# A change to a kernel

A Trainium2 kernel in raw Bass. Each change is traced through the code before it is run; then its result is given, and at the end why.

## The inputs

From the reference program:

~~~python
D_MODEL = 2048
BATCH = 1
SEQ = 256
DEPTH = 1
HEAD_DIM = 128
N_HEADS_A = 4
N_HEADS_B = 4
N_HEADS_D = 4
DIFF_DIM = HEAD_DIM // 2
CONV_CH = 512
CONV_K = 3
IDX_HEADS = 4
IDX_DIM = 64
TOPK_MAX = 256
MIX_W = 512
N_BRANCH = 4
D_FF = 4 * D_MODEL
N_BUCKETS = 32
MAX_DIST = 128
Q_BLOCK = 128
EPS = 1e-6
NEG = -1e30
IDX_SCALE = (IDX_DIM ** -0.5) * (IDX_HEADS ** -0.5)
IN_SIZES = (
    N_HEADS_A * HEAD_DIM, N_HEADS_A * HEAD_DIM, N_HEADS_A * HEAD_DIM,
    IDX_HEADS * IDX_DIM, IDX_DIM, IDX_HEADS,
    N_HEADS_B * HEAD_DIM, N_HEADS_B * HEAD_DIM, N_HEADS_B * HEAD_DIM,
    CONV_CH, CONV_CH, CONV_CH,
    N_HEADS_D * HEAD_DIM, N_HEADS_D * HEAD_DIM, N_HEADS_D * HEAD_DIM,
    N_HEADS_D,
)
D_IN = sum(IN_SIZES)
kernel_name = "hybrid_gated_dsa_diff_conv_fox"
_drawn_inputs = setup_inputs
def setup_inputs(seed: int = 0) -> dict:
    key = jax.random.key(seed)
    ks = jax.random.split(key, 24)
    n = lambda k, shape, s: jax.random.normal(k, shape, jnp.float32) * s
    D = D_MODEL
    return {
        "x": n(ks[0], (BATCH, SEQ, D), 1.0),
        "c": n(ks[1], (BATCH, D), 1.0),
        "w_ada": n(ks[2], (DEPTH, D, 6 * D), 0.5 * D ** -0.5),
        "b_ada": n(ks[3], (DEPTH, 6 * D), 0.02),
        "g_norm1": 1.0 + n(ks[4], (DEPTH, D), 0.05),
        "w_in": n(ks[5], (DEPTH, D, D_IN), D ** -0.5),
        "b_f": 2.0 + n(ks[6], (DEPTH, N_HEADS_D), 0.1),
        "conv_w": n(ks[7], (DEPTH, CONV_K, CONV_CH), CONV_K ** -0.5),
        "lam": n(ks[8], (DEPTH, 4, DIFF_DIM), 0.1),
        "g_subln": 1.0 + n(ks[9], (DEPTH, HEAD_DIM), 0.05),
        "rel_bias": n(ks[10], (N_BUCKETS, N_HEADS_A + N_HEADS_B), 0.5),
        "w_gate": n(ks[11], (DEPTH, D, N_BRANCH * D), D ** -0.5),
        "b_gate": n(ks[12], (DEPTH, N_BRANCH * D), 0.02),
        "w_branch": n(ks[13], (DEPTH, N_BRANCH, MIX_W, D), MIX_W ** -0.5),
        "w_o": n(ks[14], (DEPTH, D, D), D ** -0.5),
        "g_norm2": 1.0 + n(ks[15], (DEPTH, D), 0.05),
        "w_ff1": n(ks[16], (DEPTH, D, D_FF), D ** -0.5),
        "w_ff2": n(ks[17], (DEPTH, D_FF, D), D_FF ** -0.5),
        "g_final": 1.0 + n(ks[18], (D,), 0.05),
    }
def setup_inputs(seed=0):
    import zlib
    import numpy as np
    out = dict(_drawn_inputs(seed))
    spreads = {}
    factors = {'b_f': 64.0, 'lam': 4.81, 'g_subln': 7.835, 'b_gate': 8.0, 'g_norm2': 3.254}
    for name, (base, spread) in spreads.items():
        noise = np.random.default_rng([zlib.crc32(name.encode()), seed]).standard_normal(out[name].shape)
        drawn = base * np.exp(spread * noise) if base else spread * noise
        out[name] = __import__('jax').numpy.asarray(drawn.astype(out[name].dtype))
    for name, factor in factors.items():
        out[name] = (out[name] * factor).astype(out[name].dtype)
    return out
~~~

## The kernel

This version passes the check below. Parts that the changes do not touch are left out, as marked.

~~~python
import math
from contextlib import ExitStack
import concourse.bass as bass
from concourse import mybir
F32 = mybir.dt.float32
F32R = mybir.dt.float32r
ALU = mybir.AluOpType
ACT = mybir.ActivationFunctionType
AX_X = mybir.AxisListType.X
P = 128
D = 2048
SEQ = 256
NT = SEQ // P
KT = D // P
NB = 512
DB = D // NB
HD = 128
NH = 4
DD = HD // 2
IDX_DIM = 64
# ... lines 21 to 26 left out
IDX_SCALE = (IDX_DIM ** -0.5) * (NH ** -0.5)
LAM_INIT = 0.8 - 0.6 * math.exp(0.0)
LOG_COLS = P + SEQ
RING = 4
CK = 2
UC = KT // CK
BC = NH // CK
ADA_UNITS = 2 * DB
WIN_UNITS = 13
GATE_UNITS = 2 * 4 * DB
MIXERS = (2, 0, 1, 3)
G_WIN = ADA_UNITS * UC
G_GATE = G_WIN + WIN_UNITS * UC
G_WO = G_GATE + 4 * DB * (UC + BC)
G_FF = G_WO + DB * UC
CHUNKS = G_FF + 32 * UC
V_WIN = ADA_UNITS
V_GATE = V_WIN + WIN_UNITS
V_WO = V_GATE + GATE_UNITS
V_FF = V_WO + DB
FF_GROUPS = 4
MOD_W = 2 * NB
# ... lines 49 to 56 stand in the diff
MISC, QA, KA, VA, QB, KB, VB, BG, CG, XIN = range(10)
QD, KD, VD = QA, KA, VA
IK0 = 4 * IDX_DIM
IW0 = IK0 + IDX_DIM
# ... lines 61 to 83 left out
def build(nc, stream, mod_stream, bias_rows, x_in, c_cols, conv_cols, lam, g_subln, tab, b_f, bada_cols, g_norm1, g_norm2, g_final, out):
    base = (nc.sbuf_base + 31) // 32 * 32
    K = 1024
    def at(name, off, shape, dt=F32):
        return nc.alloc_sbuf_tensor_at(name, shape, dt, offset=base + int(off))
    raw = at("raw", 0, [P, RING, CK * NB])
    w_hi = at("w_hi", 16 * K, [P, RING, CK * NB], F32R)
    w_lo = at("w_lo", 32 * K, [P, RING, CK * NB], F32R)
    act_hi = at("act_hi", 48 * K, [P, KT, SEQ], F32R)
    act_lo = at("act_lo", 64 * K, [P, KT, SEQ], F32R)
    sq_junk = at("sq_junk", 48 * K, [P, D])
    Z = 80 * K
    ident = at("ident", Z, [P, P])
    triones = at("triones", Z + 512, [P, SEQ])
    so = [Z + 1536]
    def small(name, shape):
        n = 1
        for s in shape[1:]:
            n *= s
        t = at(name, (so[0] + 31) // 32 * 32, shape)
        so[0] = (so[0] + 31) // 32 * 32 + 4 * n
        return t
    gsub = small("gsub", [P, HD])
    convw = small("convw", [P, NH, 3])
    bf = small("bf", [P, NH])
    nlam = small("nlam", [P, 1])
    ss = small("ss", [P, 2])
    rstd = small("rstd", [P, 2])
    iws = small("iws", [P, NT, NH])
    lsig = small("lsig", [P, NT, NH])
    lsig2 = small("lsig2", [P, NT, NH])
    Ftok = small("Ftok", [P, NT, NH])
    nmax = small("nmax", [P, 2, NT, NH])
    esum = small("esum", [P, 2, NT, NH])
# ... lines 118 to 123 stand in the diff
    zt = at("zt", Z + 7 * K, [P, 2, NT, NB])
    x1 = at("x1", Z + 15 * K, [P, NT, D])
    sh1 = at("sh1", Z + 31 * K, [P, D])
    gs1 = at("gs1", Z + 39 * K, [P, D])
    cb_hi = at("cb_hi", Z + 47 * K, [P, KT, P], F32R)
    cb_lo = at("cb_lo", Z + 55 * K, [P, KT, P], F32R)
# ... lines 130 to 135 left out
    cc = at("cc", Z + 90.5 * K, [P, 3, KT])
    mirror = at("mirror", Z + 115 * K, [P, P])
    proj = at("proj", Z + 15 * K, [P, 10, NT, NB])
# ... lines 139 to 143 left out
    pr = at("pr", Z + 107 * K, [P, NH, LOG_COLS])
    pr2 = at("pr2", Z + 113 * K, [P, NH, LOG_COLS])
    iqT = at("iqT", Z + 113 * K, [IDX_DIM, NH + 1, SEQ])
# ... lines 147 to 149 left out
    bada = at("bada", Z + 125 * K, [P, 4 * KT])
    modc = at("modc", Z + 125.25 * K, [P, 4 * KT])
    modr = at("modr", Z + 125.5 * K, [KT, P])
# ... lines 153 to 155 left out
    acc = zt[:, 1].rearrange("p t n -> p (t n)")
# ... lines 157 to 159 left out
    gt1b = at("gt1b", Z + 31 * K, [P, D])
# ... lines 161 to 166 left out
    h2 = at("h2", Z + 43 * K, [P, NT, D])
# ... lines 168 to 175 left out
    with ExitStack() as ctx:
        def sem(name):
            return ctx.enter_context(nc.semaphore(name))
        ps = ctx.enter_context(nc.psum_tensor("ps", [P, 2, NT, NB], F32))
        aux = ctx.enter_context(nc.psum_tensor("aux", [P, 4, NB], F32))
# ... lines 181 to 185 left out
        aux_full = sem("aux_full")
# ... lines 187 to 201 left out
        mod_used = sem("mod_used")
# ... lines 203 to 230 left out
        x_in_again = sem("x_in_again")
# ... lines 232 to 237 left out
        x_added = sem("x_added")
# ... lines 239 to 246 left out
        def _(sp):
            def load(g, slot, first=False):
                if not first:
                    sp.wait_ge(lo_ready, g - RING + 1)
                sp.dma_start(raw[:, slot, :], stream[g]).then_inc(loaded[slot], 16)
            def load_mod(j, k, late=False):
                ring, sems = (mod_raw2, mod_in2) if late else (mod_raw, mod_in)
                if not (isinstance(j, int) and j < len(ring)):
                    sp.wait_ge(mod_used, j - len(ring) + 2)
                sp.dma_start(ring[k][:, :], mod_stream[j]).then_inc(sems[k], 16)
            def load_ahead(g, j, slot0=0, n=UC, late=False):
# ... lines 258 to 264 stand in the diff
                load(s, s, True)
            with sp.Fori(1, (G_WIN + UC) // RING + 1) as i:
                for s in range(RING):
# ... lines 268 to 271 left out
            for late, lo, hi in ((False, 0, 4), (True, 4, 8)):
                with sp.Fori(lo, hi) as i:
                    for b in range(2):
                        load_ahead(G_GATE + (2 * i + b) * (UC + BC), 3 * KT + (2 * i + b) * 4, b * (UC + BC),
                                   UC + BC, late)
            with sp.Fori(0, DB) as i:
                load_ahead(G_WO + UC * i, 7 * KT + 4 * i, late=True)
# ... lines 279 to 286 left out
        def _(pe):
            def products(dst, acts, kt, t, slot, j, first, last, one_tile=False):
                a_h, a_l = (a[:, kt, 0:P] if one_tile else a[:, kt, t * P:(t + 1) * P] for a in acts)
                wh, wl = (w[:, slot, j * NB:(j + 1) * NB] for w in (w_hi, w_lo))
                pe.matmul(dst, a_h, wh, start=first, stop=False)
                pe.matmul(dst, a_h, wl, start=False, stop=False)
                return pe.matmul(dst, a_l, wh, start=False, stop=last)
            def chunk(v_pair, acts, g, slot, c, n, tiles=NT, one_tile=False):
                pe.wait_ge(lo_ready, g + 1)
                for j in range(CK):
                    kt = c * CK + j
                    for t in range(tiles):
                        mm = products(ps[:, v_pair, t, :], acts, kt, t, slot, j, kt == 0, kt == n * CK - 1,
                                      one_tile)
                mm.then_inc(used, 1)
            def unit(v, pair, acts, g, slot0=0, n=UC, before={}, **kw):
                if not (isinstance(v, int) and v < 2):
                    pe.wait_ge(evacuated, v - 1)
                for c in range(n):
                    for step in before.get(c, ()):
# ... lines 307 to 312 left out
            def open_aux(name, halves=False):
                assert ROUNDS[rounds[0]] == name
                if rounds[0] - halves > 0:
                    pe.wait_ge(aux_free, rounds[0] - halves)
                rounds[0] += 1
            def taken(name):
                pe.wait_ge(aux_free, RND[name] + 1)
            def T(dst, src):
# ... lines 321 to 338 stand in the diff
                open_aux(f"row{r}")
                T(aux[0:KT, 0, 0:P], modc[:, KT * r:KT * (r + 1)]).then_inc(aux_full, 1)
            def heads_T(name, first, second):
                open_aux(name)
                v = aux[:, :, :].rearrange("p (q b) (h s) -> p q (b h) s", q=2, s=SEQ)
                for q, slot in enumerate((first, second)):
                    for h in range(NH):
                        for t in range(NT):
                            mm = T(v[:, q, h, t * P:(t + 1) * P], proj[:, slot, t, h * HD:(h + 1) * HD])
                mm.then_inc(aux_full, 1)
            def scores(name, rows_of, keys_of):
                open_aux(name)
                for h in range(NH):
                    q, k = rows_of(h), keys_of(h)
                    pe.matmul(aux[:, h, 0:P], q[:, 0:P], k[:, 0:P], start=True, stop=True)
                    mm = pe.matmul(aux[:, h, P:LOG_COLS], q[:, P:SEQ], k, start=True, stop=True)
                mm.then_inc(aux_full, 1)
            def probs_T(name):
                open_aux(name)
                for h in range(NH):
# ... lines 359 to 366 stand in the diff
                              start=True, stop=False)
                    mm = pe.matmul(v[:, h, P:SEQ], proj[:, slot, 1, h * HD:(h + 1) * HD], pT[:, h, SEQ:LOG_COLS],
                                   start=False, stop=True)
                mm.then_inc(aux_full, 1)
# ... lines 371 to 379 left out
            for b in range(4):
                mm = pe.matmul(aux[:, b, :], mirror[:, :], steps[:, 2 * b:2 * b + 2, :], start=True, stop=True)
            mm.then_inc(bias_full, 1)
# ... lines 383 to 388 left out
            def late_blocks(src, rnd, ready):
                return {0: (lambda: taken(rnd + "0"),),
                        2: (lambda: block_T(src, rnd, 2, ready(2)), lambda: taken(rnd + "1")),
                        4: (lambda: block_T(src, rnd, 3, ready(3)), lambda: taken(rnd + "2")),
                        6: (lambda: taken(rnd + "3"),)}
            unit(V_WIN, 0, hT, G_WIN, before={
                0: (lambda: taken("h0"),), 2: (lambda: taken("h1"),),
                4: (lambda: block_T(x1, "h", 3, (h_ready, 4)), lambda: taken("h2")), 6: (lambda: taken("h3"),)})
            with pe.Fori(0, 2) as i:
                pair_of_units(V_WIN + 1 + 2 * i, 1, hT, G_WIN + UC + 2 * UC * i)
            def idx_T():
                open_aux("idx_T")
                vi = aux[0:IDX_DIM, :, :].rearrange("p b (k s) -> p (b k) s", s=SEQ)
                for h in range(NH + 1):
                    for t in range(NT):
                        mm = T(vi[:, h, t * P:(t + 1) * P], proj[:, MISC, t, h * IDX_DIM:(h + 1) * IDX_DIM])
                mm.then_inc(aux_full, 1)
            def idx_dots():
                scores("idx_dots", lambda h: iqT[:, h, :], lambda h: iqT[:, NH, :])
            def qk_dots(name):
                scores(name, lambda h: qkT[:, 0, h, :], lambda h: qkT[:, 1, h, :])
# ... lines 410 to 412 left out
            def weights_T(name, n):
                pe.wait_ge(p_ready, n)
                probs_T(name)
            def conv_T():
                pe.wait_ge(u_ready, 1)
                heads_T("C_T", CG, BG)
            def diff_values():
                open_aux("B_o")
                vo = aux[:, 0:2, :].rearrange("p t (h d) -> p t h d", h=NH)
                for h in range(NH):
# ... lines 423 to 425 left out
                    mm = pe.matmul(vo[:, 1, h, :], pT[:, h, SEQ:LOG_COLS], v1, start=False, stop=True)
                mm.then_inc(aux_full, 1)
            def forget_T():
                pe.wait_ge(evacuated, V_WIN + 12)
                heads_T("D_qk", QD, KD)
            def forget_sums():
                pe.wait_ge(ls_ready, 1)
                open_aux("D_sums")
                vf = aux[:, 0:2, :].rearrange("p b (h s) -> p (b h) s", s=SEQ)
                for h in range(NH):
                    pe.matmul(vf[:, h, :], lsig[:, 0, h:h + 1].to_broadcast([P, P]), triones[:, :],
                              start=True, stop=False)
                    pe.matmul(vf[:, h, P:SEQ], lsig[:, 1, h:h + 1].to_broadcast([P, P]), triones[:, 0:P],
                              start=False, stop=True)
                pe.matmul(aux[:, 2, 0:NH], triones[:, 0:P], lsig[:, 0, :], start=True, stop=True)
                pe.matmul(aux[:, 2, NH:2 * NH], triones[:, P:SEQ], lsig[:, 0, :], start=True, stop=False)
                pe.matmul(aux[:, 2, NH:2 * NH], triones[:, 0:P], lsig[:, 1, :], start=False, stop=True)\
                    .then_inc(aux_full, 1)
            mixer_steps = {
                5: {0: (idx_T,), 1: (lambda: mod_sum(0),), 3: (idx_dots,), 5: (lambda: heads_T("A_qk", QA, KA),)},
                7: {0: (lambda: qk_dots("A_dots"),), 2: (lambda: heads_T("B_qk", QB, KB),)},
                8: {0: (lambda: weights_T("A_pT", 1),), 2: (lambda: values_T("A_y", VA),),
# ... lines 448 to 454 stand in the diff
            mod_sum(2)
            def gate_stage(m):
                yT = (y_hi[:, MIXERS[m]], y_lo[:, MIXERS[m]])
                g0, v0 = G_GATE + m * DB * (UC + BC), V_GATE + m * 2 * DB
                with pe.Fori(0, DB // 2) as i:
                    for b in range(2):
# ... lines 461 to 463 left out
                        if b == 0:
                            if m == 0:
                                pe.wait_ge(yc_ready, 1)
                            else:
# ... lines 468 to 488 stand in the diff
            merged_of = lambda n: (merged_ready, 2 * DB + n + 1)
            for n in range(2):
                block_T(merged, "m", n, merged_of(n))
            unit(V_WO, 1, hT, G_WO, before=late_blocks(merged, "m", merged_of))
            unit(V_WO + 1, 0, hT, G_WO + UC)
            pair_of_units(V_WO + 2, 1, hT, G_WO + 2 * UC)
            mod_sum(7)
            mod_row(3)
            normed = lambda n: (h_ready, DB + n + 1)
            for n in range(2):
                block_T(h2, "n", n, normed(n))
            late_h2 = late_blocks(h2, "n", normed)
            def hidden_T(q, j):
                pe.wait_ge(aux_free, len(ROUNDS) + 4 * q + j)
                pe.wait_ge(a_ready, 4 * q + j + 1)
                for k in range(4):
                    for t in range(NT):
                        mm = T(vb[:, k, t * P:(t + 1) * P], zt[:, j % 2, t, k * P:(k + 1) * P])
                mm.then_inc(aux_full, 1)
            aT = (a_hi, a_lo)
            def group(q, first=False):
                v, g = V_FF + 2 * DB * q, G_FF + 2 * DB * UC * q
                for j in range(DB):
                    before = {3: (lambda: hidden_T(q, j - 1),)} if j else late_h2 if first else {}
                    unit(v + j, (1 + j) % 2, hT, g + j * UC, before=before)
                v, g = v + DB, g + DB * UC
                stands = lambda n: pe.wait_ge(aux_free, len(ROUNDS) + 4 * q + n)
                for j in range(DB):
                    before = {} if j else {0: (lambda: stands(3),), 3: (lambda: hidden_T(q, DB - 1),),
                                           6: (lambda: stands(4),)}
                    unit(v + j, (1 + j) % 2, aT, g + j * UC, before=before)
            group(0, True)
            with pe.Fori(1, FF_GROUPS) as q:
                group(q)
        @block.scalar
        def _(act):
            link = Links(act, act_step)
            def split(g, slot):
                act.wait_ge(loaded[slot], (g - slot) * 4 + 16)
                if not (isinstance(g, int) and g < RING):
                    act.wait_ge(used, g - RING + 1)
                act.activation(w_hi[:, slot, :], raw[:, slot, :], ACT.Copy).then_inc(hi_ready, 1)
            def ahead(g, slot0=0, n=UC, before={}, last=False):
                for c in range(n):
                    for step in before.get(c, ()):
                        step()
                    if not (last and c >= n - RING):
                        split(g + RING + c, (slot0 + c) % RING)
# ... lines 537 to 545 left out
            ahead(0)
# ... lines 547 to 552 left out
            act.activation(rstd[:, :], ss[:, :], ACT.Sqrt).then_inc(root, 1)
            ahead(UC)
            with act.Fori(1, 3) as i:
                for b in range(2):
                    ahead((2 * i + b) * UC)
            auxw = aux[:, :, :].rearrange("p b n -> p (b n)")
            aux8 = aux[:, :, :].rearrange("p b (k s) -> p (b k) s", s=SEQ)
            aux4 = aux[:, 0:2, :].rearrange("p b (h s) -> p (b h) s", s=SEQ)
            def hi_from_aux(dst, src, name):
                act.wait_ge(aux_full, RND[name] + 1)
                act.activation(dst, src, ACT.Copy).then_inc(aux_hi, 1)
            def block_hi(rnd, n):
                hi_from_aux(act_hi[:, 4 * n:4 * n + 4, :], aux8[:, 4 * (n % 2):4 * (n % 2) + 4, :], f"{rnd}{n}")
            def take_aux(dst, src, name, func=ACT.Copy):
                act.wait_ge(aux_full, RND[name] + 1)
                act.activation(dst, src, func).then_inc(aux_free, 1)
            def take_qk(name):
                take_aux(qkT[:, :, :, :].rearrange("p q h s -> p (q h s)"), auxw, name)
            def take_pT(name):
                take_aux(pT[:, :, :], aux[:, :, 0:LOG_COLS], name)
            def take_row(r):
                if r:
                    act.wait_ge(row_out, 16 * r)
                take_aux(modr[:, :], aux[0:KT, 0, 0:P], f"row{r}")
                act.wait_ge(aux_free, RND[f"row{r}"] + 1)
                act.dma_start(mods_d.ap()[r], modr[:, :]).then_inc(row_out, 16)
            def exps_of(buf, c, n, heads):
                act.wait_ge(neg_max, n)
                for h in heads:
                    for t, (c0, c1) in enumerate(((0, P), (P, LOG_COLS))):
                        act.activation(buf[:, h, c0:c1], buf[:, h, c0:c1], ACT.Exp, bias=nmax[:, c, t, h:h + 1],
                                       accum_out=esum[:, c, t, h:h + 1]).then_inc(exps, 1)
            act.wait_ge(bias_full, 1)
            act.activation(Bm[:, :, :], aux8, ACT.Copy).then_inc(bias_turned, 1)
            block_hi("h", 0)
            ahead(6 * UC)
            block_hi("h", 1)
            ahead(7 * UC)
# ... lines 591 to 595 left out
            def conv_hi():
                act.wait_ge(yc_raw, 1)
                act.activation(y_hi[:, 2, :, :], pr[:, :, 0:SEQ], ACT.Copy).then_inc(yc_hi, 1)
            def norm_root():
                act.wait_ge(yb_var, 1)
                act.activation(rec[:, 1, :, :], rec[:, 0, :, :], ACT.Sqrt).then_inc(yb_root, 1)
            G = G_WIN
            ahead(G, before={4: (lambda: block_hi("h", 3),)})
            with act.Fori(0, 2) as i:
                for b in range(2):
                    ahead(G + UC + (2 * i + b) * UC)
            first, second = (0, 1), (2, 3)
            mixer_steps = {
                5: {0: (lambda: take_aux(iqT[:, :, :], aux8[0:IDX_DIM, 0:NH + 1, :], "idx_T"),),
                    3: (lambda: take_aux(pr[:, :, :], aux[:, :, 0:LOG_COLS], "idx_dots", ACT.Relu),),
                    5: (lambda: take_qk("A_qk"),)},
                6: {0: (log_f,)},
                7: {2: (lambda: take_qk("B_qk"),), 3: (lambda: exps_of(pr, 0, 1, first),),
                    5: (lambda: exps_of(pr, 0, 1, second),)},
                8: {0: (lambda: take_pT("A_pT"),), 2: (lambda: hi_from_aux(y_hi[:, 0, :, :], aux4, "A_y"),),
                    5: (lambda: exps_of(pr, 0, 2, first),), 7: (lambda: exps_of(pr, 0, 2, second),)},
                9: {0: (lambda: exps_of(pr2, 1, 3, first),), 1: (lambda: exps_of(pr2, 1, 3, second),),
                    2: (lambda: take_row(0),), 6: (lambda: take_pT("B_pT"),)},
                10: {1: (lambda: take_qk("C_T"),),
# ... lines 620 to 626 stand in the diff
                act.wait_ge(used, G + (u + 1) * UC)
# ... lines 628 to 634 stand in the diff
                    for b in range(2):
                        g, s = g0 + (2 * i + b) * (UC + BC), b * (UC + BC)
                        ahead(g, s)
                        act.wait_ge(evacuated, V_GATE + 2 * (m * DB + 2 * i + b) + 1)
                        act.activation(zt[:, 0], zt[:, 0], ACT.Sigmoid).then_inc(gate_ready, 1)
                        ahead(g + UC, s + UC, BC)
            gate_stage(0)
            take_pT("D_pT")
            take_row(1)
            gate_stage(1)
            hi_from_aux(y_hi[:, 1, :, :], aux4, "B_y")
            gate_stage(2)
            hi_from_aux(y_hi[:, 3, :, :], aux4, "D_y")
# ... lines 648 to 650 left out
                block_hi("m", n)
            def squares(n, added):
                act.wait_ge(x_added, added)
                for t in range(NT):
# ... lines 655 to 660 stand in the diff
            def late_hi(rnd):
# ... lines 662 to 670 stand in the diff
                act.wait_ge(evacuated, V_FF + 2 * DB * q + j + 1)
                act.activation(zt[:, j % 2], zt[:, j % 2], ACT.Square).then_inc(a_ready, 1)
            def hidden_hi(q, j):
                act.wait_ge(aux_full, len(ROUNDS) + 4 * q + j + 1)
                act.activation(a_hi[:, 4 * j:4 * j + 4, :], aux4, ACT.Copy).then_inc(aux_hi, 1)
            def ff_group(q, start=False, last=False):
                g = G_FF + 2 * DB * UC * q
                for j in range(DB):
                    ahead(g + j * UC, before={3: (lambda: hidden_hi(q, j - 1),)} if j else
                          late_hi("n") if start else {})
                    square(q, j)
                g = g + DB * UC
                for j in range(DB):
# ... lines 684 to 690 stand in the diff
            ff_group(FF_GROUPS - 1, last=True)
            norm_root_of(3)
        @block.vector
        def _(dve):
            link = Links(dve, dve_step)
            def split(g, slot):
                dve.wait_ge(hi_ready, g + 1)
                dve.tensor_tensor(w_lo[:, slot, :], raw[:, slot, :], w_hi[:, slot, :].bitcast(F32), ALU.subtract)\
                    .then_inc(lo_ready, 1)
            def ahead(g, slot0=0, n=UC, before={}, after={}, last=False):
                for c in range(n):
                    for step in before.get(c, ()):
                        step()
                    if not (last and c >= n - RING):
                        split(g + RING + c, (slot0 + c) % RING)
                    for step in after.get(c, ()):
                        step()
            def mod_step(j, kt, k, late=False):
                ring, sems = (mod_raw2, mod_in2) if late else (mod_raw, mod_in)
                nth = j - k - (5 * KT if late else 0)
                dve.wait_ge(sems[k], nth * (16 // len(ring)) + 16)
                dve.wait_ge(mod_used, j + 1)
# ... lines 713 to 724 stand in the diff
            def lo_from_aux(dst, src, hi, name):
                dve.wait_ge(aux_hi, HI_ROUNDS.index(name) + 1)
                dve.tensor_tensor(dst, src, hi.bitcast(F32), ALU.subtract).then_inc(aux_free, 1)
            aux8 = aux[:, :, :].rearrange("p b (k s) -> p (b k) s", s=SEQ)
            aux4 = aux[:, 0:2, :].rearrange("p b (h s) -> p (b h) s", s=SEQ)
            def block_lo(rnd, n):
                lo_from_aux(act_lo[:, 4 * n:4 * n + 4, :], aux8[:, 4 * (n % 2):4 * (n % 2) + 4, :],
                            act_hi[:, 4 * n:4 * n + 4, :], f"{rnd}{n}")
# ... lines 733 to 736 left out
            cw = csil[:, :].unsqueeze(2).to_broadcast([P, KT, P])
# ... lines 738 to 743 left out
            dve.tensor_reduce(lsum[:, 0:2], lprod[:, :, :], AX_X, ALU.add).then_inc(lam_sum, 1)
# ... lines 745 to 750 left out
            link(dve.tensor_scalar(nlam[:, :], nlam[:, :], -LAM_INIT, None, ALU.add))
            def variance(n):
                dve.tensor_scalar(ss[:, :], ss[:, :], 1.0 / D, EPS, ALU.mult, ALU.add).then_inc(var_ready, 1)
                dve.wait_ge(root, n)
                link(dve.reciprocal(rstd[:, :], rstd[:, :]))
            def evac_begin(v_end):
                dve.wait_ge(used, v_end)
# ... lines 758 to 765 left out
            def ada_evac(u, dst, i):
                b = u % 2 if isinstance(u, int) else None
                dve.wait_ge(brow_in[b], 16 * i + 16)
                dve.tensor_tensor(dst, ps[:, b, 0, :], brow[:, b, :], ALU.add).then_inc(evacuated, 1)
# ... lines 770 to 777 left out
            dve.memset(acc, 0.0).then_inc(mod_used, 1)
# ... lines 779 to 801 left out
            def logits(buf, scale, head0, name):
                dve.wait_ge(aux_full, RND[name] + 1)
                link.step(dve.scalar_tensor_tensor(buf[:, :, 0:P], aux[:, :, 0:P], scale,
                                                   Bm[:, head0:head0 + NH, P:SEQ], ALU.mult, ALU.add))
                dve.scalar_tensor_tensor(buf[:, :, P:LOG_COLS], aux[:, :, P:LOG_COLS], scale,
                                         Bm[:, head0:head0 + NH, :], ALU.mult, ALU.add).then_inc(aux_free, 1)
# ... lines 808 to 820 left out
            def small_inputs():
# ... lines 822 to 826 left out
            def index_scores():
                dve.wait_ge(aux_free, RND["idx_dots"] + 1)
# ... lines 829 to 841 left out
            def top8(r):
                if r == 0:
                    dve.wait_ge(score_masked, 1)
                src = score if r == 0 else work
                for t, (c0, c1) in enumerate(spans):
                    link.step(dve.max(m8[:, t, :], src[:, c0:c1]))
                link.wait()
                for t, (c0, c1) in enumerate(spans):
                    link.step(dve.match_replace(work[:, c0:c1], m8[:, t, :], src[:, c0:c1], TAKEN))
                link.wait()
# ... lines 852 to 861 left out
            def softmax_end(n):
                dve.wait_ge(exps, n * NT * NH)
                link(dve.reciprocal(rec[:, 0, :, :], esum[:, 0, :, :]))
                weigh(pr, rec[:, 0], p_ready)
# ... lines 866 to 872 left out
            def diff_weights0():
# ... lines 874 to 876 left out
            def diff_weights1():
# ... lines 878 to 882 left out
                dve.tensor_tensor(pr[:, :, :], pr[:, :, :], pr2[:, :, :], ALU.add).then_inc(p_ready, 1)
            def diff_norm():
                dve.wait_ge(aux_free, RND["B_o"] + 1)
# ... lines 886 to 890 left out
            def diff_scale():
# ... lines 892 to 900 left out
            def conv_tap(d):
                if d == 0:
                    dve.wait_ge(aux_free, RND["C_T"] + 1)
                for k in range(NH):
                    if d == 0:
                        ins = dve.tensor_scalar(pr[:, k, 0:SEQ], qkT[:, 0, k, :], convw[:, k, 2:3], None, ALU.mult)
                    else:
                        ins = dve.scalar_tensor_tensor(pr[:, k, d:SEQ], qkT[:, 0, k, 0:SEQ - d],
                                                       convw[:, k, 2 - d:3 - d], pr[:, k, d:SEQ], ALU.mult, ALU.add)
                    link.step(ins)
                link.wait()
            def conv_end():
                dve.tensor_tensor(pr[:, :, 0:SEQ], pr[:, :, 0:SEQ], qkT[:, 1, :, :], ALU.mult).then_inc(yc_raw, 1)
            def conv_lo():
                dve.wait_ge(yc_hi, 1)
                dve.tensor_tensor(y_lo[:, 2, :, :], pr[:, :, 0:SEQ], y_hi[:, 2, :, :].bitcast(F32), ALU.subtract)\
                    .then_inc(yc_ready, 1)
            def forget_terms():
                dve.wait_ge(aux_full, RND["D_sums"] + 1)
                link(dve.tensor_scalar(Ftok[:, :, :].rearrange("p t h -> p (t h)"), aux[:, 2, 0:2 * NH], 1.0, None,
                                       ALU.mult))
                for h in range(NH):
                    for t, (c0, c1) in enumerate(spans):
                        ins = dve.tensor_scalar(pr[:, h, c0:c1], aux4[:, h, 0:c1 - c0], -1.0, Ftok[:, t, h:h + 1],
                                                ALU.mult, ALU.add)
# ... lines 926 to 929 left out
            def forget_logits():
                link.wait()
                dve.wait_ge(aux_free, RND["D_sums"] + 1)
                dve.wait_ge(dm_ready, 1)
                dve.wait_ge(aux_full, RND["D_dots"] + 1)
                link.step(dve.scalar_tensor_tensor(pr[:, :, 0:P], aux[:, :, 0:P], HD ** -0.5, pr[:, :, 0:P],
                                                   ALU.mult, ALU.add))
                dve.scalar_tensor_tensor(pr[:, :, P:LOG_COLS], aux[:, :, P:LOG_COLS], HD ** -0.5,
                                         pr[:, :, P:LOG_COLS], ALU.mult, ALU.add).then_inc(aux_free, 1)
                link.wait()
                dve.wait_ge(aux_free, RND["D_dots"] + 1)
                softmax_max(pr, 0)
            mixer_steps = {
                5: {0: (small_inputs,), 1: (lambda: take_mod(0),), 4: (index_scores,), 6: (lambda: top8(0),),
                    7: (lambda: top8(1),)},
                6: {**{c: (lambda c=c: top8(c + 2),) for c in range(6)}, 6: (select,)},
                7: {0: (sparse_logits,), 7: (lambda: softmax_end(1),)},
                8: {1: (log_forget,), 2: (lambda: lo_from_aux(y_lo[:, 0, :, :], aux4, y_hi[:, 0, :, :], "A_y"),),
                    4: (lambda: diff_logits(0, pr),), 6: (lambda: diff_logits(1, pr2),)},
# ... lines 949 to 961 stand in the diff
                with dve.Fori(0, DB // 2) as i:
                    for b in range(2):
                        n = 2 * i + b
                        g, s = g0 + n * (UC + BC), b * (UC + BC)
                        ahead(g, s, after=mod_steps(3 * KT + 4 * (m * DB + n), 8 * i + 4 * b, m > 1))
                        evac_begin(g + UC)
                        dve.wait_ge(brow_in[b], (ADA_UNITS + m * DB) * 8 + 16 * i + 16)
                        dve.tensor_tensor(zt[:, 0], ps[:, 1], wide(brow[:, b, :], NT), ALU.add).then_inc(evacuated, 1)
                        ahead(g + UC, s + UC, BC)
                        evac_begin(g + UC + BC)
                        dve.wait_ge(gate_ready, m * DB + n + 1)
                        col = bass.ts(n, NB)
                        if m == 0:
                            dve.tensor_tensor(merged[:, :, col], ps[:, 0], zt[:, 0], ALU.mult).then_inc(evacuated, 1)
                        else:
# ... lines 977 to 979 left out
                                dve.wait_ge(merged_ready, (m - 2) * DB + n + 1)
                            dve.tensor_tensor(merged[:, :, col], merged[:, :, col], zt[:, 0], ALU.add)\
                                .then_inc(merged_ready, 1)
# ... lines 983 to 993 stand in the diff
                block_lo("m", n)
            def add_to_x(v, col, pair, b, gate, added=None):
                dve.tensor_tensor(zt[:, b], ps[:, pair], wide(gate[:, col], NT), ALU.mult)\
                    .then_inc(evacuated, 1)
                dve.wait_ge(evacuated, v + 1)
                if added is not None:
                    dve.wait_ge(x_added, added)
                dve.tensor_tensor(x3[:, :, col], x3[:, :, col], zt[:, b], ALU.add).then_inc(x_added, 1)
            def scale_rows():
                dve.wait_ge(scale_in, 32)
                dve.scalar_tensor_tensor(gs2[:, :], gs2[:, :], 1.0, gnb[:, :], ALU.add, ALU.mult).then_inc(gs2_ready, 1)
            def late_lo(rnd):
# ... lines 1006 to 1025 stand in the diff
            for n in range(1, DB):
                norm_block(h2, x3, n, gs2, sh2b)
                if n < 3:
                    block_lo("n", n - 1)
# ... lines 1030 to 1033 left out
            def ff_group(q, start=False, last=False):
                v, g = V_FF + 2 * DB * q, G_FF + 2 * DB * UC * q
                for j in range(DB):
                    ahead(g + j * UC, before={3: (lambda: hidden_lo(q, j - 1),)} if j else
                          late_lo("n") if start else {})
                    evac_begin(g + (j + 1) * UC)
                    dve.tensor_scalar(zt[:, j % 2], ps[:, (1 + j) % 2], 0.0, None, ALU.max).then_inc(evacuated, 1)
                v, g = v + DB, g + DB * UC
                for j in range(DB):
                    ahead(g + j * UC, before={} if j else {3: (lambda: hidden_lo(q, DB - 1),)},
                          last=last and j == DB - 1)
                    evac_begin(g + (j + 1) * UC)
                    if start and j == 0:
                        dve.wait_ge(gate_in, 16)
                    add_to_x(v + j, slice(j * NB, (j + 1) * NB), (1 + j) % 2, j % 2, gt2b,
                             DB * (1 + q) + j)
            ff_group(0, start=True)
            with dve.Fori(1, FF_GROUPS - 1) as q:
                ff_group(q)
            ff_group(FF_GROUPS - 1, last=True)
# ... lines 1054 to 1056 left out
            for t, col in OUT_PARTS:
                dve.scalar_tensor_tensor(x3[:, t, col], x3[:, t, col], rstd[:, t:t + 1], gnb[:, col], ALU.mult, ALU.mult)\
                    .then_inc(fin_ready, 1)
        @block.gpsimd
        def _(pool):
# ... lines 1062 to 1112 left out
            pool.dma_start(gt1b[:, :], mod_of(0)).then_inc(x_in_again, 16)
            for b in range(2):
                gate_row(0, b, b)
            pool.wait_ge(aux_free, RND["D_sums"] + 1)
# ... lines 1117 to 1121 left out
            pool.wait_ge(aux_free, RND["D_y"] + 1)
            pool.dma_start(x3[:, :, :], x_v).then_inc(x_in_again, 16)
# ... lines 1124 to 1131 left out
            pool.wait_ge(x_added, DB)
# ... lines 1133 to 1189 left out
~~~

## The check

Each version is built for the chip and then run in the instruction-level simulator with its race detector on. The run must end, and the outputs must be finite and agree with the reference within bounds. A version can fail by a data race, a semaphore race, a deadlock, NaN or inf, wrong values, a read of memory that it has not written, or a refusal by the build. The simulator fills memory that was never written with NaN and refuses most reads of bytes that still belong to an earlier tile.

## Change 1, to the kernel above

~~~diff
--- before.py
+++ after.py
@@ -49,8 +49,8 @@
 MOD_BLOCKS = 4 * D // MOD_W
 MOD_STEPS = MOD_BLOCKS * KT
 ROUNDS = ["h0", "h1", "h2", "h3", "idx_T", "mod0", "idx_dots", "A_qk", "A_dots", "B_qk", "A_pT", "A_y",
-          "B_dots0", "B_dots1", "mod1", "row0", "B_pT", "C_T", "B_o", "D_qk", "D_sums", "D_dots", "mod2",
-          "D_pT", "mod3", "row1", "B_y", "mod4", "D_y", "mod5", "row2", "mod6", "m0", "m1", "m2", "m3",
+          "B_dots0", "B_dots1", "mod1", "row0", "B_pT", "C_T", "B_o", "D_sums", "D_qk", "D_dots", "mod2",
+          "mod3", "D_pT", "row1", "mod4", "B_y", "mod5", "D_y", "row2", "mod6", "m0", "m1", "m2", "m3",
           "mod7", "row3", "n0", "n1", "n2", "n3"]
 RND = {name: i for i, name in enumerate(ROUNDS)}
 HI_ROUNDS = [r for r in ROUNDS if r[0] in "hmn" and len(r) == 2 or r in ("A_y", "B_y", "D_y")]
@@ -118,6 +118,7 @@
     rec = small("rec", [P, 2, NT, NH])
     m8 = small("m8", [P, NT, 8])
     ss4 = small("ss4", [P, NT, DB])
+    spare = small("spare", [P, 1])
     csil = small("csil", [P, KT])
     assert so[0] <= Z + 3 * K
     brow = at("brow", Z + 3 * K, [P, 2, NB])
@@ -258,7 +259,7 @@
                 k = 0
                 for c in range(n):
                     load(g + RING + c, (slot0 + c) % RING)
-                    if k < 4 and c == min(2 * k + (2 if late else 0), UC - 1):
+                    if k < 4 and c == 2 * k + late:
                         load_mod(j + k, k % (2 if late else 4), late)
                         k += 1
             for s in range(RING):
@@ -321,18 +322,18 @@
                 k, m = src.shape[0], src.shape[1]
                 return pe.transpose(dst, src, ident[0:k, 0:k])
             def block_T(src, rnd, n, ready):
-                open_aux(f"{rnd}{n}", halves=n > 0)
+                open_aux(f"{rnd}{n}", halves=n > 0 or rnd != "h")
                 pe.wait_ge(*ready)
                 v = aux[:, 2 * (n % 2):2 * (n % 2) + 2, :].rearrange("p b (k s) -> p (b k) s", s=SEQ)
                 for k in range(4):
                     for t in range(NT):
                         mm = T(v[:, k, t * P:(t + 1) * P], src[:, t, (4 * n + k) * P:(4 * n + k + 1) * P])
                 mm.then_inc(aux_full, 1)
-            def mod_sum(d):
-                open_aux(f"mod{d}")
+            def mod_sum(d, halves=False):
+                open_aux(f"mod{d}", halves)
                 pe.wait_ge(mod_used, 1 + KT * (d + 1))
                 for k in range(MOD_W // P):
-                    mm = pe.matmul(aux[:, 0, k:k + 1], acc[:, k * P:(k + 1) * P], triones[:, SEQ - 1:SEQ],
+                    mm = pe.matmul(aux[:, 2, k:k + 1], acc[:, k * P:(k + 1) * P], triones[:, SEQ - 1:SEQ],
                                    start=True, stop=True)
                 mm.then_inc(aux_full, 1)
             def mod_row(r):
@@ -359,8 +360,8 @@
                     for b in range(3):
                         mm = T(aux[:, h, b * P:(b + 1) * P], pr[:, h, b * P:(b + 1) * P])
                 mm.then_inc(aux_full, 1)
-            def values_T(name, slot):
-                open_aux(name)
+            def values_T(name, slot, halves=False):
+                open_aux(name, halves)
                 v = aux[:, 0:2, :].rearrange("p b (h s) -> p (b h) s", s=SEQ)
                 for h in range(NH):
                     pe.matmul(v[:, h, :], proj[:, slot, 0, h * HD:(h + 1) * HD], pT[:, h, 0:SEQ],
@@ -448,7 +449,8 @@
                     4: (lambda: diff_dots(0),), 6: (lambda: diff_dots(1),)},
                 9: {1: (lambda: mod_sum(1),), 2: (lambda: mod_row(0),), 6: (lambda: weights_T("B_pT", 2),)},
                 10: {1: (conv_T,), 4: (diff_values,)},
-                12: {1: (forget_T,), 3: (forget_sums,), 5: (lambda: qk_dots("D_dots"),)},
+                11: {4: (forget_sums,)},
+                12: {1: (forget_T,), 3: (lambda: qk_dots("D_dots"),)},
             }
             for u in range(5, WIN_UNITS):
                 unit(V_WIN + u, u % 2, hT, G_WIN + u * UC, before=mixer_steps.get(u, {}))
@@ -468,21 +470,21 @@
                                 taken({1: "A_y", 2: "B_y", 3: "D_y"}[m])
                         unit(v + 1, 0, yT, g + UC, slot0=b * (UC + BC) + UC, n=BC)
             gate_stage(0)
+            mod_sum(3)
             weights_T("D_pT", 3)
-            mod_sum(3)
             mod_row(1)
             gate_stage(1)
+            mod_sum(4)
             pe.wait_ge(yb_ready, 1)
-            open_aux("B_y")
+            open_aux("B_y", halves=True)
             vb = aux[:, 0:2, :].rearrange("p b (h s) -> p (b h) s", s=SEQ)
             for h in range(NH):
                 for t in range(NT):
                     mm = T(vb[:, h, t * P:(t + 1) * P], ob[:, t, h, :])
             mm.then_inc(aux_full, 1)
-            mod_sum(4)
             gate_stage(2)
-            values_T("D_y", VD)
             mod_sum(5)
+            values_T("D_y", VD, halves=True)
             mod_row(2)
             gate_stage(3)
             mod_sum(6)
@@ -620,7 +622,8 @@
                      4: (lambda: take_aux(ob[:, :, :, :].rearrange("p t h d -> p (t h d)"), auxw[:, 0:NT * NB],
                                           "B_o"),), 7: (norm_root,)},
                 11: {2: (conv_hi,)},
-                12: {1: (lambda: take_qk("D_qk"),)},
+                12: {1: (lambda: take_qk("D_qk"),), 5: (lambda: exps_of(pr, 0, 4, first),),
+                     6: (lambda: exps_of(pr, 0, 4, second),)},
             }
             for u in range(5, WIN_UNITS):
                 ahead(G + u * UC, before=mixer_steps.get(u, {}))
@@ -628,7 +631,6 @@
                 act.wait_ge(evacuated, V_WIN + u)
                 act.activation(proj[:, (0, QA, KA, VA, QB, KB, VB, BG, CG, XIN, QD, KD, VD)[u]], ps[:, u % 2],
                                ACT.Copy).then_inc(evacuated, 1)
-            exps_of(pr, 0, 4, range(NH))
             def gate_stage(m):
                 g0 = G_GATE + m * DB * (UC + BC)
                 with act.Fori(0, DB // 2) as i:
@@ -655,6 +657,9 @@
                     sq = act.activation(h2[:, t, n * NB:(n + 1) * NB], x3[:, t, n * NB:(n + 1) * NB], ACT.Square,
                                         accum_out=ss4[:, t, n:n + 1])
                 sq.then_inc(squared, 1)
+            def squares_last(n, added):
+                act.activation(spare[:, :], rstd[:, 0:1], ACT.Sqrt)
+                squares(n, added)
             def norm_root_of(n):
                 act.wait_ge(var_ready, n)
                 act.activation(rstd[:, :], ss[:, :], ACT.Sqrt).then_inc(root, 1)
@@ -662,9 +667,9 @@
                 return {2: (lambda: block_hi(rnd, 2),), 4: (lambda: block_hi(rnd, 3),)}
             for n in range(DB):
                 ahead(G_WO + n * UC, before={} if n else late_hi("m"))
-                squares(n, n + 1)
+                (squares if n < DB - 1 else squares_last)(n, n + 1)
+            norm_root_of(2)
             take_row(3)
-            norm_root_of(2)
             for n in range(2):
                 block_hi("n", n)
             def square(q, j):
@@ -684,7 +689,7 @@
                     ahead(g + j * UC, before={} if j else {3: (lambda: hidden_hi(q, DB - 1),)},
                           last=last and j == DB - 1)
                     if last:
-                        squares(j, DB * FF_GROUPS + j + 1)
+                        (squares if j < DB - 1 else squares_last)(j, DB * FF_GROUPS + j + 1)
             ff_group(0, start=True)
             with act.Fori(1, FF_GROUPS - 1) as q:
                 ff_group(q)
@@ -713,12 +718,12 @@
                 dve.scalar_tensor_tensor(acc, ring[k][:, :], csil[:, bass.ds(kt, 1)], acc, ALU.mult, ALU.add)\
                     .then_inc(mod_used, 1)
             def mod_steps(j, kt, late=False):
-                return {2 * k + 1: (lambda k=k: mod_step(j + k, kt + k, k % (2 if late else 4), late),)
+                return {2 * k: (lambda k=k: mod_step(j + k, kt + k, k % (2 if late else 4), late),)
                         for k in range(4)}
             def take_mod(d):
                 dve.wait_ge(aux_full, RND[f"mod{d}"] + 1)
                 n = MOD_W // P
-                dve.tensor_tensor(modc[:, n * d:n * (d + 1)], aux[:, 0, 0:n], bada[:, n * d:n * (d + 1)], ALU.add)\
+                dve.tensor_tensor(modc[:, n * d:n * (d + 1)], aux[:, 2, 0:n], bada[:, n * d:n * (d + 1)], ALU.add)\
                     .then_inc(aux_free, 1)
                 if d < MOD_BLOCKS - 1:
                     link(dve.memset(acc, 0.0))
@@ -949,13 +954,12 @@
                 9: {1: (lambda: take_mod(1),), 3: (diff_weights0,), 4: (diff_weights1,)},
                 10: {0: (conv_input,), 2: (lambda: conv_tap(0),), 3: (lambda: conv_tap(1),),
                      4: (lambda: conv_tap(2), conv_end), 6: (diff_norm,)},
-                11: {1: (diff_scale,), 3: (conv_lo,)},
-                12: {3: (forget_terms,), 6: (forget_logits,)},
+                11: {1: (diff_scale,), 3: (conv_lo,), 5: (forget_terms,)},
+                12: {4: (forget_logits,), 7: (lambda: softmax_end(4),)},
             }
             for u in range(5, WIN_UNITS):
                 ahead(G_WIN + u * UC, before=mixer_steps[u], after=mod_steps(4 * (u - 1), 4 * (u - 1) % KT))
             take_mod(2)
-            softmax_end(4)
             dve.wait_ge(evacuated, V_GATE)
             def gate_stage(m):
                 g0 = G_GATE + m * DB * (UC + BC)
@@ -983,11 +987,11 @@
             gate_stage(0)
             take_mod(3)
             gate_stage(1)
+            take_mod(4)
             lo_from_aux(y_lo[:, 1, :, :], aux4, y_hi[:, 1, :, :], "B_y")
-            take_mod(4)
             gate_stage(2)
+            take_mod(5)
             lo_from_aux(y_lo[:, 3, :, :], aux4, y_hi[:, 3, :, :], "D_y")
-            take_mod(5)
             gate_stage(3)
             take_mod(6)
             for n in range(2):
@@ -1006,20 +1010,18 @@
                 return {2: (lambda: block_lo(rnd, 2),), 4: (lambda: block_lo(rnd, 3),)}
             for n in range(DB):
                 g = G_WO + n * UC
-                ahead(g, before={0: late_lo("m"), 2: {4: (scale_rows,)}}.get(n, {}),
+                def residual(n=n):
+                    evac_begin(G_WO + (n + 1) * UC)
+                    dve.wait_ge(*((x_added, n) if n else (x_in_again, 32)))
+                    add_to_x(V_WO + n, slice(n * NB, (n + 1) * NB), (n + 1) % 2, 0, gt1b)
+                ahead(g, before={**{0: late_lo("m"), 2: {4: (scale_rows,)}}.get(n, {}), 7: (residual,)},
                       after=mod_steps(7 * KT + 4 * n, 4 * n, True))
-                evac_begin(g + UC)
-                if n == 0:
-                    dve.wait_ge(x_in_again, 32)
-                else:
-                    dve.wait_ge(x_added, n)
-                add_to_x(V_WO + n, slice(n * NB, (n + 1) * NB), (n + 1) % 2, 0, gt1b)
-            take_mod(7)
             def row_sums(n):
                 dve.wait_ge(squared, DB * n)
                 link(dve.tensor_reduce(ss[:, :], ss4[:, :, :], AX_X, ALU.add))
             row_sums(1)
             variance(2)
+            take_mod(7)
             dve.wait_ge(gs2_ready, 1)
             dve.wait_ge(shift_in, 16)
             norm_block(h2, x3, 0, gs2, sh2b)
~~~

### Trace

1. The hunks in order.
- ROUNDS: D_sums before D_qk, mod3 before D_pT, mod4 before B_y, mod5 before D_y. Indices of aux_free/aux_full waits move.
- `spare` [P,1], a small SBUF tile.
- SP: the mod loads go at chunk 2k, or 2k+1 when late.
- PE `block_T`: `halves` is now true for every "m" and "n" round. `mod_sum` writes PSUM bank 2 of aux, not bank 0.
- `values_T` gains `halves`. `forget_sums` moves to unit 11, D_dots to 12:3. mod3/4/5 are summed ahead of D_pT, B_y, D_y.
- ACT: exps of D at 12:5 and 12:6; `squares_last` adds a Sqrt into `spare`; `norm_root_of(2)` before `take_row(3)`.
- DVE: mod steps after chunk 2k; `take_mod` reads bank 2; forget_terms at 11:5, forget_logits 12:4, softmax_end 12:7; takes reordered; WO residual before chunk 7; `take_mod(7)` after `variance(2)`.

2. ROUNDS against PE program order. PE opens B_o (10:4), D_sums (11:4), D_qk (12:1), D_dots (12:3), mod2, mod3, D_pT, row1, mod4, B_y, mod5, D_y, row2, mod6, m0. The list has the same sequence, so the assert in `open_aux` holds.

3. Space for `spare`. From Z+1536: gsub ends at 2048, convw 2096, bf 2128, nlam 2148, ss 2184, rstd 2216, iws 2256, lsig 2288, lsig2 2320, Ftok 2352, nmax 2432 on 32-byte starts (2368+64), esum 2496, rec 2560, m8 2624, ss4 2656. `spare` takes 2656 to 2660 and csil 2688 to 2752. The limit is 3072, so the assert holds.

4. Late mod loads: can SP and DVE block each other? Step k runs on DVE after split g+RING+2k. Its load sits at SP chunk 2k+1, behind `load(g+RING+2k+1)`, which waits lo_ready g+2k+2. For k=0 that is g+2, for k=3 g+8; DVE has already issued through g+4 and g+10. `load_mod` with two slots waits `mod_used, j - 2 + 2`: for k=2 it needs step 0 (after chunk 0), for k=3 step 1 (after chunk 2). No cycle. The early form, chunk 2k, is easier still.

5. Unit 12. PE issues D_dots before chunk 3, which needs D_qk taken by ACT at 12:1. DVE reaches 12:4 having split g+4 to g+7, so PE can pass every chunk of the unit. ACT at 12:5 waits neg_max 4 from DVE 12:4; before that it needs used g+5, and chunk g+4 was split at DVE c=0. DVE at 12:7 waits 32 exps, the last from ACT before chunk 6, which needs used g+6. No cycle.

6. `forget_terms` at 11:5 writes pr. ACT reads pr in `conv_hi` at 11:2; DVE has waited `yc_hi, 1` in `conv_lo` at 11:3, so that read is over. qkT is overwritten by D_qk's take at 12:1, after ACT waited `yc_raw, 1`, which follows conv_end's read. Closed. Pool's lines after its D_sums wait are left out, so whether they relied on D_qk being taken cannot be judged.

7. WO residual before chunk 7. It waits used G_WO+8(n+1). The last chunk g+7 needs lo_ready g+8, supplied by the split at c=3. x_in_again or x_added keeps its former condition. ACT's `squares(n)` waits x_added n+1 after its own ahead, whose last split needs only used. No cycle for n=0 or n=3.

8. `squares_last` reads rstd. The first use finds variance(1)'s reciprocal, the later one variance(2)'s, both already followed by h_ready work that ACT's block rounds depend on. DVE's next reciprocal waits `root`, raised by ACT later. Source and destination are SBUF F32 and the value is positive. Closed.

9. `halves=True` for B_y and D_y. B_y writes banks 0 and 1 and waits aux_free RND[B_y]-1 = RND[mod4]. mod4 was opened with the full wait, so only mod4, in bank 2, can be outstanding. DVE takes mod4 first and then B_y, so counts stay in order. D_y with mod5 is the same.

10. m0 and m1. m0 waits RND[mod6]; mod6 alone is outstanding, in bank 2, while m0 writes banks 0 and 1. m1 writes banks 2 and 3 and waits RND[m0], the count that mod6's take supplies, ahead of m0's on DVE. Closed.

11. n0: which round precedes it, and in which bank? The list ends `"mod7", "row3", "n0"`. `mod_row` still writes `T(aux[0:KT, 0, 0:P], ...)`, bank 0. `block_T` for n=0 writes `aux[:, 0:2, :]`, banks 0 and 1. With `halves` true, n0 waits `aux_free, rounds[0] - 1`, that is RND[row3]. This count is met when mod7 is taken; the take of row3 would make it RND[n0]. So the wait no longer covers ACT's read of bank 0 in `take_row(3)`.

12. Does another wait order that read before n0? PE also waits `(h_ready, DB + 1)`, raised by DVE's norm_block 0. DVE's path to it is `squared`, `root` 2, take_mod(7), `gs2_ready`, `shift_in`. ACT now issues `norm_root_of(2)` before `take_row(3)`, so root 2 says nothing of the row read. take_mod(7) precedes row3's transpose altogether. gs2_ready comes from `scale_rows` in WO unit 2, before mod7. shift_in comes from Pool lines left out; the last row is what DVE separately awaits as `gate_in` in the feed-forward group, so the shift row is not row3. norm_block's body is left out too, but its arguments, h2, x3, gs2 and sh2b, do not include modr or aux.

13. Concrete interleaving: DVE raises aux_free for mod7 and starts norm_block 0. PE transposes row3 into bank 0 and raises aux_full. ACT may still be short of reading it. DVE finishes block 0, PE passes both waits and writes bank 0, partitions 0 to 127, over ACT's source at partitions 0 to 15. The overlap is in the same bytes. In the PSUM page of the Trainium skill, a TensorE write and a ScalarE read on one bank and quadrant must be guarded by a semaphore, else they can collide. On usual timing the small ACT read may end first, but nothing printed makes it so, and the race detector looks for such ordering.

14. n1 afterwards waits RND[n0] and touches banks 2 and 3, so it adds nothing. The later ACT `block_hi("n", 0)` sits behind take_row(3) in ACT's queue, but that orders the reader of n0, not its writer.

15. Weighing: steps 2 to 10 close on counts. The remaining fault is n0's PE write of aux bank 0 against ACT's read of row3 there. The wait is one round short and moving the root removed the other possible link. Values might well come out right; the expected report is an unordered PSUM access. The reservation is the unprinted norm_block and Pool lines.

Verdict before the run: it fails with a data race (chance of passing: 14 in 100).

### Result

The version failed with a data race.

~~~text
RaceCondition: Single-core race (core 0)
WRITE(zt_75) without proper synchronization with prior op READ(zt_75) which is PE instruction #923, but this WRITE is only synchronized with PE instructions through #922.
Prior Instruction I-1819 :  PE Matmult wait:S[mod_used]>=17 out=[dt.float32@aux_set+1024:[[2048, 128], [1, 1]]] in=[dt.float32@triones_56_set+255:[[256, 128], [1, 1]], dt.float32@zt_75_set+1024:[[2048, 128], [1, 128]]] start_tensor_calc=True stop_tensor_calc=True tile_size=(128, 128) tile_position=(0, 0) 
Current Instruction I-9460 : DVE TensorScalarPtr wait:S[mod_used]>=17 out=[dt.float32@zt_75_set+1024:[[2048, 128], [1, 1024]]] in=[dt.float32@mod_raw0_104_set:[[1024, 128], [1, 1024]], dt.float32@csil_73_set:[[16, 128], [1, 1]], dt.float32@zt_75_set+1024:[[2048, 128], [1, 1024]]] op0=AluOpType.mult reverse0=False op1=AluOpType.add reverse1=False apply_transpose=False is_tensor_scalar_addr=False is_scalar_tensor_tensor=True is_tensor_tensor_scan=False negate_second_output=False  update:S[mod_used]++1
~~~

## Trying a fix

The prior op, waiting `mod_used>=17`, is the first PE matmul of `mod_sum(0)`: it reads `acc` (zt+1024) into bank 2. The current op is the DVE `mod_step` for j=16, also waiting 17. Nothing orders the two. With `2 * k`, step 16 runs after chunk 0 of unit 5, but `take_mod(0)`, which waits for the sum and clears `acc`, stands before chunk 1. The former `2 * k + 1` kept it behind. Unit 9 repeats this: step 32 precedes `take_mod(1)`. Each take must precede its unit's first step; moving both takes to chunk 0 keeps the step schedule. Step 11's n0 fault is also present: `halves` admits n0 into bank 0 before `take_row(3)` reads it. Only "m" may relax its first round.

~~~diff
--- before.py
+++ after.py
@@ -323,5 +323,5 @@
                 return pe.transpose(dst, src, ident[0:k, 0:k])
             def block_T(src, rnd, n, ready):
-                open_aux(f"{rnd}{n}", halves=n > 0 or rnd != "h")
+                open_aux(f"{rnd}{n}", halves=n > 0 or rnd == "m")
                 pe.wait_ge(*ready)
                 v = aux[:, 2 * (n % 2):2 * (n % 2) + 2, :].rearrange("p b (k s) -> p (b k) s", s=SEQ)
@@ -946,5 +946,5 @@
                 softmax_max(pr, 0)
             mixer_steps = {
-                5: {0: (small_inputs,), 1: (lambda: take_mod(0),), 4: (index_scores,), 6: (lambda: top8(0),),
+                5: {0: (small_inputs, lambda: take_mod(0)), 4: (index_scores,), 6: (lambda: top8(0),),
                     7: (lambda: top8(1),)},
                 6: {**{c: (lambda c=c: top8(c + 2),) for c in range(6)}, 6: (select,)},
@@ -952,5 +952,5 @@
                 8: {1: (log_forget,), 2: (lambda: lo_from_aux(y_lo[:, 0, :, :], aux4, y_hi[:, 0, :, :], "A_y"),),
                     4: (lambda: diff_logits(0, pr),), 6: (lambda: diff_logits(1, pr2),)},
-                9: {1: (lambda: take_mod(1),), 3: (diff_weights0,), 4: (diff_weights1,)},
+                9: {0: (lambda: take_mod(1),), 3: (diff_weights0,), 4: (diff_weights1,)},
                 10: {0: (conv_input,), 2: (lambda: conv_tap(0),), 3: (lambda: conv_tap(1),),
                      4: (lambda: conv_tap(2), conv_end), 6: (diff_norm,)},
~~~

Steps 16 and 32 now follow the sum's completion and the clearing of `acc`. The earlier takes should not deadlock: PE reaches chunk 1 with chunks 0 and 1 already split in the preceding unit, and ACT takes `idx_T` without waiting on DVE. n0 now waits for row3's take, which ACT issues before it needs n0. The remaining risk is the left-out Pool code after its D_sums wait, whose meaning moved with ROUNDS; a pass is more likely than not. Chance of passing: 71 in 100.

The patched version passed the check.

The run confirms that the three edits together end the race; the patched version was not run on a chip. The unit 5 move cures the reported fault. The unit 9 and n0 edits were not tested alone. The code shows that unit 9 needs its edit: without it, `take_mod(1)` would clear step 32's term as `take_mod(0)` clears step 16's. Whether n0 needs its edit rests on left-out lines, so the fix's "Step 11's n0 fault is also present" says more than is shown. Given up: DVE now holds its first split of units 5 and 9 until PE's sum is taken, and n0 no longer overlaps `take_row(3)`. The forecast's risk in left-out Pool code did not show.

## Why change 1 failed

The rule comes from the message and the code: a write must be ordered after the earlier read of the same bytes, and one count that releases both orders neither. Before the change, the `aux_full` wait in `take_mod` stood between PE's sum and the block's first step.

A chip would be harmed too: `take_mod(0)` issues `dve.memset(acc, 0.0)`, which erases step 16's term in any order (not run).

The trace in hindsight. The forecast of a data race was right. Its cause was not the one reported: the trace settled on row3 against n0 in aux bank 0. Step 4 examined the moved steps only for deadlock and never set step 16 against `take_mod(0)`.

Step 15 is false in "The remaining fault is n0's PE write"; the unordered write in unit 5 was there too and is the one reported. Step 3 is false in "iws 2256, lsig 2288, lsig2 2320, Ftok 2352": the ends are 2272, 2304, 2336 and 2368; its total stands. Step 7 is false in "whose last split needs only used": `split` on ACT also waits for `loaded`. That load waits for lo_ready g+8, which DVE's split at c=3 supplies, so its finding of no cycle stands.

Steps 11 to 13 show a likely second race, resting on the left-out `norm_block` and Pool lines. The runs do not settle it: the first stopped at unit 5, and the patched version makes n0 wait for row3's take.

To carry over. When accumulation steps move earlier in a pipelined unit, compare the first step of each new block with the place where the previous sum is read and the accumulator cleared; the same semaphore count may release both.
